# A change to a kernel

A Trainium2 kernel in raw Bass. Each change is traced through the code before it is run; then its result is given, and at the end why.

## The inputs

From the reference program:

~~~python
D_MODEL = 1024
BATCH = 1
SEQ = 512
DEPTH = 2
DEC_BATCH = 1
DEC_SEQ = 32
PAST_LEN = 1024
CHUNK = 64
POOL_WINDOWS = (2, 4, 8, 16)
POOL_GROUPS = len(POOL_WINDOWS)
POOL_WIDTH = D_MODEL // 2
POOL_GD = POOL_WIDTH // POOL_GROUPS
POOL_BUF = max(POOL_WINDOWS) - 1
RET_HEADS = 4
RET_DK = D_MODEL // 8
RET_DV = D_MODEL // 8
RET_WIDTH = RET_HEADS * RET_DV
N_BRANCH = 2
IN_WIDTH = POOL_WIDTH + 4 * RET_WIDTH + N_BRANCH * D_MODEL
D_FF = ((8 * D_MODEL // 3 + 127) // 128) * 128
N_MOD = 9
ROPE_BASE = 10000.0
EPS = 1e-6
kernel_name = "hybrid_pool_retention_streaming_step"
F32 = jnp.float32
_drawn_inputs = setup_inputs
def setup_inputs(seed: int = 0) -> dict:
    key = jax.random.key(seed)
    ks = jax.random.split(key, 24)
    D = D_MODEL
    def nrm(k, shape, s):
        return jax.random.normal(k, shape, jnp.float32) * s
    return {
        "x_prompt": nrm(ks[0], (BATCH, SEQ, D), 1.0),
        "x_sample": nrm(ks[1], (DEC_BATCH, DEC_SEQ, D), 1.0),
        "c_prompt": nrm(ks[2], (BATCH, D), 1.0),
        "c_sample": nrm(ks[3], (DEC_BATCH, D), 1.0),
        "cache_pool": nrm(ks[4], (DEPTH, DEC_BATCH, POOL_BUF, POOL_WIDTH), 1.0),
        "state_ret": nrm(ks[5], (DEPTH, DEC_BATCH, RET_HEADS, RET_DK, RET_DV), 0.3),
        "w_ada": nrm(ks[6], (DEPTH, D, N_MOD * D), 0.5 * D ** -0.5),
        "b_ada": nrm(ks[7], (DEPTH, N_MOD * D), 0.01),
        "norm_g": 1.0 + nrm(ks[8], (DEPTH, 3, D), 0.1),
        "w_up1": nrm(ks[9], (DEPTH, D, 2 * D_FF), D ** -0.5),
        "w_down1": nrm(ks[10], (DEPTH, D_FF, D), D_FF ** -0.5),
        "w_up2": nrm(ks[11], (DEPTH, D, 2 * D_FF), D ** -0.5),
        "w_down2": nrm(ks[12], (DEPTH, D_FF, D), D_FF ** -0.5),
        "w_in": nrm(ks[13], (DEPTH, D, IN_WIDTH), D ** -0.5),
        "pool_map": nrm(ks[14], (DEPTH, POOL_GROUPS, POOL_GD, POOL_GD), POOL_GD ** -0.5),
        "pool_scale": 1.0 + nrm(ks[15], (DEPTH, POOL_WIDTH), 0.1),
        "w_pool_out": nrm(ks[16], (DEPTH, POOL_WIDTH, D), POOL_WIDTH ** -0.5),
        "ret_gn": 1.0 + nrm(ks[17], (DEPTH, RET_WIDTH), 0.1),
        "w_ret_out": nrm(ks[18], (DEPTH, RET_WIDTH, D), RET_WIDTH ** -0.5),
        "w_o": nrm(ks[19], (DEPTH, D, D), D ** -0.5),
        "final_g": 1.0 + nrm(ks[20], (D,), 0.1),
    }
def setup_inputs(seed=0):
    import zlib
    import numpy as np
    out = dict(_drawn_inputs(seed))
    spreads = {}
    factors = {'ret_gn': 3.525}
    for name, (base, spread) in spreads.items():
        noise = np.random.default_rng([zlib.crc32(name.encode()), seed]).standard_normal(out[name].shape)
        drawn = base * np.exp(spread * noise) if base else spread * noise
        out[name] = __import__('jax').numpy.asarray(drawn.astype(out[name].dtype))
    for name, factor in factors.items():
        out[name] = (out[name] * factor).astype(out[name].dtype)
    return out
~~~

## The kernel

This version passes the check below. Parts that the changes do not touch are left out, as marked.

~~~python
from contextlib import ExitStack
import numpy as np
import concourse.bass as bass
from concourse import mybir
ALU = mybir.AluOpType
ACT = mybir.ActivationFunctionType
F32 = mybir.dt.float32
F32R = mybir.dt.float32r
P = 128
D = 1024
TP, TS = 512, 32
T = TP + TS
HT = T // 2
KD = D // P
# ... lines 15 to 20 left out
PW = HALO + TP + HALO + TS
S0 = HALO + TP + HALO
SLOT = 2 * KD * P
# ... lines 24 to 29 left out
JB = TP // P
# ... lines 31 to 34 left out
R_B, R_N, R_PS, R_GN, R_FG, R_ALL = 0, 72, 96, 100, 104, 112
# ... lines 36 to 39 left out
K_ZETA = K_XI + HEADS * TS
K_ZETAS = K_ZETA + HEADS * JB
K_GBLK = K_ZETAS + HEADS
K_INV = K_GBLK + HEADS
K_FOLD = K_INV + GROUPS * 16
K_ALL = K_FOLD + 7 * 32
# ... lines 46 to 52 stand in the diff
       ("win", 3), ("g", 1), ("hi", 0), ("norm", 2), ("mean", 3), ("lo", 0), ("map", 1), ("var", 3), ("hi_side", 1),
       ("state", 3), ("norm", 3), ("gate", 1), ("lo_side", 1), ("ret", 0), ("ret", 1))
W_COLS = {"w": SLOT, "w_map": 2 * P, "hi": SLOT, "lo": SLOT, "hi_side": W_SIDE, "lo_side": W_SIDE}
INNER = {("qk", 2): ("mean", 0), ("pool", 1): ("var", 0), ("qk", 3): ("mean", 1), ("v", 1): ("var", 1),
         ("g", 0): ("mean", 2), ("g", 1): ("var", 2)}
MASKED = (0, TP, 2 * TP - P, 3 * TP - 3 * P, 4 * TP - 6 * P)
SLOTS = {}
for step_ in (("pool", 0), ("qk", 0)) + MID:
    if step_[0] in ("qk", "v", "pool", "map", "g"):
        SLOTS[step_] = len(SLOTS) % 2
def moved(layer, stage):
    first, last = ((4, 16), (16, 24), (24, 36), (36, 36))[2 * layer + stage // 2]
# ... lines 65 to 70 left out
    def at(self, more=0):
        return self.n + more
    def step(self, k=1):
        self.n += k
def halves(ap):
    return ap.rearrange("p (h t) -> p h t", h=2)
def trunk_kernel(nc, x_prompt, x_sample, c_prompt, c_sample, cache_pool, state_ret, w_ada, b_ada,
# ... lines 78 to 81 left out
    with ctx:
        def sb(name, shape, dt=F32, stack=ctx):
            return stack.enter_context(nc.sbuf_tensor(name, [P, *shape], dt))
        def sem(name):
            return ctx.enter_context(nc.semaphore(name))
        x = sb("x", [KD, T])
        sb("before_h_hi", [40])
        h_hi = sb("h_hi", [KD, T], F32R)
        sb("before_h_lo", [32])
        h_lo = sb("h_lo", [KD, T], F32R)
        sb("behind_h", [56])
        raw = [sb(f"raw{p}", [SLOT]) for p in range(2)]
        w_hi = [sb(f"w_hi{p}", [SLOT], F32R) for p in range(2)]
        w_lo = [sb(f"w_lo{p}", [SLOT], F32R) for p in range(2)]
# ... lines 96 to 108 left out
        acted = sb("acted", [2, 2, HT])
# ... lines 110 to 122 left out
        with ExitStack() as st:
            q = sb("q", [HEADS, T], stack=st)
            with ExitStack() as st2:
# ... lines 126 to 128 left out
                with ExitStack() as st3:
# ... lines 130 to 132 left out
                    win = [sb(f"win{n}", [PW], stack=st3) for n in range(2)]
# ... lines 134 to 140 left out
        acc = ctx.enter_context(nc.psum_tensor("acc", [P, 4, 512], F32))
        ps_mod = ctx.enter_context(nc.psum_tensor("ps_mod", [P, 512], F32))
        ps_misc = ctx.enter_context(nc.psum_tensor("ps_misc", [P, 512], F32))
# ... lines 144 to 158 left out
        ada_landed = [sem(f"ada_landed{n}") for n in range(RING)]
        ada_used = sem("ada_used")
        mods_summed = sem("mods_summed")
        parts_ready = sem("parts_ready")
        c_ready = sem("c_ready")
# ... lines 164 to 169 stand in the diff
        row_copied = sem("row_copied")
        rows_turned = sem("rows_turned")
        acted_ok = sem("acted_ok")
        u_ready = sem("u_ready")
# ... lines 174 to 178 left out
        h_rounded = sem("h_rounded")
        h_ready = [sem(f"h_ready{p}") for p in range(2)]
        swapped = sem("swapped")
# ... lines 182 to 200 left out
        side_ready = sem("side_ready")
# ... lines 202 to 210 left out
        dve_step = sem("dve_step")
        def pair_banks(p, columns=HT):
            return acc[:, 2 * p:2 * p + 2, 0:columns]
# ... lines 214 to 220 left out
        def late_square(c, hf):
            return acted[:, c, hf, :]
# ... lines 223 to 225 left out
        def tile_banks(t):
            if t in (0, 2):
                return ps_mod[:, :], ps_misc[:, :]
            p = 0 if t < JB else 1
            return acc[0:rows_of_tile(t), 2 * p, :], acc[0:rows_of_tile(t), 2 * p + 1, :]
# ... lines 231 to 234 left out
        def mod_cols(s, j=0, n=24):
            return ps_mod[:, 48 * s + 2 * j:48 * s + 2 * (j + n)].rearrange("p (j g) -> p j g", g=2)
        first_raw = ada_raw + more_raw
        def first_bank(c):
            return (ps_misc[:, :], ps_sum[:, 0, :], ps_misc[:, :], ps_mod[:, :])[c]
# ... lines 240 to 251 left out
        def tallies(count):
            return [Tally() for _ in range(count)]
        @block.sync
        def _(sp):
            unit, = tallies(1)
            for n, t in enumerate((c_prompt, c_sample)):
                sp.dma_start(c_rows[n * KD:(n + 1) * KD, :], t.rearrange("a (k f) -> (a k) f", f=P)).then_inc(c_landed, 16)
            def load(p, first_part, second_part):
                if unit.n >= 2:
                    sp.wait_ge(w_split, unit.at(-1))
                for dst, src in (first_part, second_part):
                    sp.dma_start(dst, src).then_inc(raw_landed[p], 16)
                unit.step()
            def rows_of(w, layer):
                return w.rearrange("l (k p) n -> p l k n", p=P)[:, layer]
# ... lines 267 to 347 left out
        def _(pool):
            rounded, squared, added = tallies(3)
            def odd_h(q):
# ... lines 351 to 353 left out
                pool.wait_ge(h_rounded, rounded.at())
                pool.tensor_tensor(h_lo[:, kk, own], scaled_x(q), h_hi[:, kk, own].bitcast(F32), ALU.subtract)\
                    .then_inc(h_ready[1], 1)
# ... lines 357 to 394 left out
            def window_sums(g, layer):
# ... lines 396 to 399 left out
                for n in range(g + 1):
                    if n:
                        pool.wait_ge(doubled, layer * 10 + (g * (g + 1) // 2 + n))
                    dst = win[n % 2]
                    pool.tensor_tensor(dst[:, 2 * span - 1:PW], src[:, 2 * span - 1:PW], src[:, span - 1:PW - span],
                                       ALU.add).then_inc(doubled, 1)
                    src, span = dst[:, :], 2 * span
            ada, = tallies(1)
# ... lines 408 to 422 left out
                bring(layer, 2)
                turn(last=layer == DEPTH - 1)
        @block.tensor
        def _(pe):
# ... lines 427 to 432 stand in the diff
                unit.step()
            def take(p):
                pe.wait_ge(acc_free[p], pairs[p].at(1))
            def done(p, ins):
                ins.then_inc(acc_ready[p], 1)
                pairs[p].step()
            def product(out, ws, xs, nk, ready=None, inside={}):
                for kk in range(nk):
                    if kk in inside:
                        inside[kk]()
                    if ready is not None and kk in (0, nk - 1):
                        pe.wait_ge(u_ready, ready + (2 * kk if kk else 2 * nk - 4))
                    for n, (a, b) in enumerate(((0, 0), (0, 1), (1, 0))):
                        last = mm(out, ws(a, kk), xs(b, kk), start=(kk == 0 and n == 0),
                                  stop=(kk == nk - 1 and n == 2))
                return last
            def cols(hf):
                return slice(hf * HT, (hf + 1) * HT)
            def parts(hi, lo, hf):
                return lambda b, kk: (hi, lo)[b][:, kk, cols(hf)]
            def w_view(p, pattern, n, **sizes):
                return [t[p][:, 0:n].rearrange(pattern, **sizes) for t in (w_hi, w_lo)]
            def unit_half(p, hf, bank, follow=False, second=False):
                w = w_view(p, "p (b k n) -> p b k n", SLOT, b=2, k=KD)
# ... lines 457 to 468 stand in the diff
                else:
                    for b in range(2):
                        if second and b:
                            begin_unit()
                        form = product
                        if second and b == 0:
                            pe.wait_ge(w_rounded, unit.at(1))
                            form = second_opens
                        last = form(acc[:, 2 * bank + b, 0:HT], lambda a, kk: w[a][:, b, kk, :],
                                    parts(h_hi, h_lo, hf), KD)
                done(bank, last)
# ... lines 480 to 483 left out
            def high_then_low(out, ws, xs, nk, low_part):
                for n, (a, b) in enumerate(((0, 0), (0, 1), (1, 0))):
# ... lines 486 to 490 left out
            def block_unit(p, place=None, between=None, early=False):
# ... lines 492 to 495 left out
                w = w_view(p, "p (b k n) -> p b k n", SLOT, b=2, k=KD)
                for hf in range(2):
                    take(hf)
                    for b in range(2):
                        operands = (acc[:, 2 * hf + b, 0:HT], lambda a, kk: w[a][:, b, kk, :],
                                    parts(h_hi, h_lo, hf), KD)
                        if early and not hf and not b:
                            last = high_then_low(*operands, begin_unit)
                        else:
                            last = product(*operands)
                    done(hf, last)
                    if place is not None:
                        mods(place[0], place[1] + hf)
                    if hf == 0 and between is not None:
# ... lines 510 to 611 left out
            def turn_tile(t, first, behind):
                banks = tile_banks(t)
# ... lines 614 to 644 left out
            def ffn(todo, last_stage=False):
                for half in range(2):
                    place = half * (2 * HK + KD) - 4
                    for n in range(HK):
                        if half == 0 and n == 0:
                            open_stage()
                            unit_half(1, 1, 1)
# ... lines 652 to 656 left out
                    for n in range(KD):
                        begin_unit()
                        w = w_view((half + 1 + n) % 2, "p (k n) -> p k n", HK * P, k=HK)
                        take(n % 2)
                        for hf in range(2):
# ... lines 662 to 667 left out
                            last = product(acc[:, 2 * (n % 2) + hf, 0:HT], lambda a, kk: w[a][:, kk, :],
                                           parts(u_hi, u_lo, hf), HK,
                                           u_first + hf if n == 0 else None, inside)
                            if half and n == KD - 1 and hf == 0:
                                done(1, last)
                        done(n % 2, last)
                        mods(todo, place + n)
            def scores(hd):
# ... lines 676 to 678 left out
                score(1, ps_misc[:, 0:TP - P])
                score(3, ps_misc[:, TP - P:TP]).then_inc(sc_ready, 1)
                pe.wait_ge(state_ok, heads.at())
                score(0, ps_mod[:, :]).then_inc(sc_ready, 1)
# ... lines 683 to 694 left out
            def values(hd):
# ... lines 696 to 699 left out
                for p in range(2):
                    pe.wait_ge(acc_free[p], v_copied[p])
# ... lines 702 to 711 left out
                for b in range(JB):
                    pe.matmul(ps_mod[:, 0:DK], kz[:, b, :], v[:, b, own], start=(b == 0), stop=(b == JB - 1))
                pe.matmul(ps_mod[:, DK:2 * DK], kz[0:TS, JB, :], v[0:TS, JB, own], start=True, stop=True)\
# ... lines 715 to 717 left out
            def group_sum(kind, hd):
# ... lines 719 to 728 left out
                for hf in range(2):
                    last = pe.matmul(ps_sum[:, hf, 0:HT], const[:, K_ONE:K_ONE + P], src[:, cols(hf)],
                                     start=True, stop=True)
                last.then_inc(group_summed, 1)
            def middle():
                for kind, n in MID:
                    slot = SLOTS.get((kind, n))
# ... lines 736 to 748 stand in the diff
                            for b in range(2):
                                last = pe.matmul(ps_misc[0:HALO, (2 * s + b) * P:(2 * s + b + 1) * P],
                                                 pf[:, b, c0:c0 + HALO], ident, is_transpose=True, start=True,
                                                 stop=True)
                        last.then_inc(tails_t, 1)
                    elif kind == "v":
                        begin_unit()
                        w = w_view(slot, "p (k n) -> p k n", SLOT, k=KD)
                        for t in range(TOK):
                            p = t % 2
                            rows = P if t < JB else TS
                            take(p)
                            done(p, product(acc[0:rows, 2 * p, 0:256],
                                            lambda a, kk: (h_hi, h_lo)[a][:, kk, t * P:t * P + rows],
# ... lines 763 to 766 left out
                    elif kind == "map":
                        begin_unit()
                        w = w_view(slot, "p (g n) -> p g n", 2 * P, g=2)
                        for e in range(2):
# ... lines 771 to 773 left out
                            take(e)
                            for hf in range(2):
                                last = product(acc[:, 2 * e + hf, 0:HT], lambda a, kk: w[a][:, e, :],
                                               lambda b, kk: (yp_hi, yp_lo)[b][:, g, cols(hf)], 1)
                            done(e, last)
                    elif kind == "sc":
# ... lines 780 to 784 left out
                side_t.step(4 + 4)
                for mh in range(2):
                    def gate_out(i):
                        first_out = mh == 0 and i == 0
                        block_unit(0, early=first_out)
                        pe.wait_ge(side_ready, side_t.at(-4 if first_out else 0))
                        begin_unit()
                        w = w_view(1, "p (b k n) -> p b k n", 2 * 4 * P, b=2, k=4)
                        if first_out:
                            for hf in range(2):
                                take(hf)
                                product(acc[:, 2 * hf, 0:HT], lambda a, kk: w[a][:, 0, kk, :], parts(yp_hi, yp_lo, hf), 4)
                            for hf in range(2):
                                for kk in range(4):
                                    if hf == 0:
                                        pe.wait_ge(side_ready, side_t.at(kk - 3))
                                    for n, (a, b) in enumerate(((0, 0), (0, 1), (1, 0))):
                                        last = mm(acc[:, 2 * hf + 1, 0:HT], w[a][:, 1, kk, :],
                                                  (ry_hi, ry_lo)[b][:, kk, cols(hf)],
                                                  start=(kk == 0 and n == 0), stop=(kk == 3 and n == 2))
                                done(hf, last)
                            return
                        for hf in range(2):
                            take(hf)
                            product(acc[:, 2 * hf, 0:HT], lambda a, kk: w[a][:, 0, kk, :], parts(yp_hi, yp_lo, hf), 4)
                            done(hf, product(acc[:, 2 * hf + 1, 0:HT], lambda a, kk: w[a][:, 1, kk, :],
                                             parts(ry_hi, ry_lo, hf), 4))
                    for i in range(4):
                        gate_out(i)
                    side_t.step(8)
                    pe.wait_ge(side_ready, side_t.at(-2))
                    def last_outs(w):
                        for hf in range(2):
                            for p in range(2):
                                take(p)
                                for b in (2 * p, 2 * p + 1):
                                    last = product(acc[:, b, 0:HT], lambda a, kk: w[a][:, kk, b * P:(b + 1) * P],
                                                   parts(m_hi, m_lo, hf), 4)
                                done(p, last)
                                if hf and p == 0:
                                    outs_sum(0)
                    def outs(i):
                        begin_unit()
                        w = w_view(i, "p (k n) -> p k n", SLOT, k=4)
# ... lines 829 to 846 stand in the diff
            pe.wait_ge(rows_copied, 2 * DEPTH)
            pe.wait_ge(row_copied, 2)
            column_sum(0, 0, 1)
            column_sum(1, 0, 1)
# ... lines 851 to 862 left out
        def _(act):
            land0, land1, pair0, pair1, norms, added, scale_t, pf_t, y_t, gated_t, kz_t, heads = tallies(12)
            pairs, lands = (pair0, pair1), (land0, land1)
# ... lines 866 to 869 left out
            for p in range(2):
                act.sem_inc(acc_free[p], 1)
            act.dma_start(const[:, 0:K_COS], consts[:, 0:K_COS]).then_inc(ident_in, 16)
            act.dma_start(x_in[:, 0:JB, :], x_prompt[0].rearrange("(b p) f -> p b f", p=P)).then_inc(x_landed, 16)
# ... lines 874 to 880 stand in the diff
            def rest_of_const():
                act.dma_start(const[:, K_COS:K_ALL], consts[:, K_COS:K_ALL]).then_inc(const_in, 16)
            def split(p, n=SLOT):
                act.wait_ge(raw_landed[p], lands[p].at(1) * 32)
                act.activation(w_hi[p][:, 0:n], raw[p][:, 0:n], ACT.Copy).then_inc(w_rounded, 1)
                lands[p].step()
            def wait_group(p):
                act.wait_ge(acc_ready[p], pairs[p].at(1))
                pairs[p].step()
# ... lines 890 to 896 left out
            def norm_root(hf):
                norms.step()
                act.wait_ge(sums_ready, norms.at())
                act.activation(rstd[:, hf * HT:(hf + 1) * HT], ps_sum[:, hf, 0:HT], ACT.Sqrt, scale=1.0 / D, bias=eps)\
                    .then_inc(root_ok, 1)
            def round_h(s, q):
# ... lines 903 to 906 left out
                for a, b, g in own_spans(half):
                    last = act.activation(h_hi[:, kk, a:b], to[:, a - half * HT:b - half * HT], ACT.Identity,
                                          bias=coef[:, s, 0, kk, g:g + 1], scale=1.0)
                if kk % 2:
                    for a, b, g in own_spans(half):
                        part = to[:, a - half * HT:b - half * HT]
                        last = act.activation(part, part, ACT.Identity, bias=coef[:, s, 0, kk, g:g + 1], scale=1.0)
                last.then_inc(h_rounded, 1)
            def last_square(hf):
                wait_group(1)
                square(KD - 1, (acc_free[1], pair1.at(1)), hf * HT, (hf + 1) * HT)
            def square_pair(c, p, hf):
                wait_group(p)
                act.wait_ge(acc_free[p], pairs[p].at(1))
                to = acted[:, :, hf, :] if c else prod[:, :, hf, :]
# ... lines 922 to 958 left out
            act.activation(c_silu[:, :], ps_mod[:, 0:2 * KD], ACT.Silu).then_inc(c_ok, 1)
            copy_row(0)
            for kk in range(KD):
                pairs[kk % 2].step()
                square(kk, (acc_free[kk % 2], pairs[kk % 2].at(1)))
            act.wait_ge(rows_t, 1)
            for layer in range(DEPTH):
                o = layer * 192
                act.activation(vec_t[:, layer * R_ALL:(layer + 1) * R_ALL], ps_sum[:, 1, o:o + R_ALL], ACT.Copy)\
                    .then_inc(rows_copied, 1)
                act.activation(cache_t[:, layer * R_CACHE:(layer + 1) * R_CACHE],
                               ps_sum[:, 1, o + R_ALL:o + R_ALL + R_CACHE], ACT.Copy).then_inc(rows_copied, 1)
            copy_row(1)
            copy_row(2)
            def down_steps(n, p, last_half):
                wait_group(p)
                if last_half:
                    square(n, (acc_free[p], pairs[p].at(1)))
            def ffn(s, last_stage):
                def swish(p):
                    wait_group(p)
                    act.activation(acted[:, p, 0, :], acc[:, 2 * p, 0:HT], ACT.Silu).then_inc(acted_ok, 1)
# ... lines 981 to 990 stand in the diff
                            swish(1)
                            continue
                        if half == 0 and n == 1:
                            continue
                        if n:
                            split((half + n + 1) % 2, SLOT if n + 1 < HK else W_DOWN)
                        for hf in range(2):
                            swish(hf)
                    split(half, W_DOWN)
                    for n in range(KD - half):
                        if half and n == KD - 2 and not last_stage:
                            wait_group(0)
                            split(0, SLOT)
                            square(n, (acc_free[0], pair0.at(1)))
# ... lines 1005 to 1008 left out
                        if not (half == 1 and last_stage and n >= KD - 2):
                            split((half + 1 + n) % 2, W_DOWN if n + 2 < KD else SLOT)
            def middle():
                def weighted_keys(hd):
                    kz_t.step()
                    act.wait_ge(kt_ready, kz_t.at())
                    for b in range(JB):
                        last = act.activation(kz[:, b, :], ps_sum[:, 0, b * P:(b + 1) * P], ACT.Copy,
                                              scale=const[:, K_ZETA + hd * JB + b:K_ZETA + hd * JB + b + 1])
                    last.then_inc(kz_ok, 1)
                def result(hd):
                    y_t.step()
                    act.wait_ge(y_ready, y_t.at())
                    act.activation(q[:, hd, 0:TP], ps_sum[:, 0, :], ACT.Copy)
                    act.activation(q[:, hd, TP:T], ps_sum[:, 1, 288:288 + TS], ACT.Copy).then_inc(y_copied, 1)
# ... lines 1024 to 1030 left out
                def group_step(kind, n):
                    groups.step()
                    if kind == "mean":
                        act.wait_ge(group_read, groups.at())
                        act.activation(gn_sq[:, :], q[:, n, :], ACT.Square).then_inc(gn_squared, 1)
                    else:
                        act.wait_ge(group_summed, groups.at())
                        act.activation(halves(rstd[:, :]), ps_sum[:, :, 0:HT], ACT.Sqrt, scale=1.0 / DK, bias=eps)\
# ... lines 1039 to 1042 left out
                def swap(hf, p):
                    wait_group(p)
                    z = acted[:, hf, :, :]
                    act.activation(z[64:128], acc[0:64, 2 * p:2 * p + 2, 0:HT], ACT.Copy)
                    act.activation(z[0:64], acc[64:128, 2 * p:2 * p + 2, 0:HT], ACT.Copy).then_inc(swapped, 1)
                def pool_half(hf, p):
                    wait_group(p)
                    if hf == 0:
                        act.activation(pf[:, :, HALO:HALO + HT], pair_banks(p), ACT.Copy).then_inc(acc_free[p], 1)
                    else:
                        act.activation(pf[:, :, HALO + HT:HALO + TP], acc[:, 2 * p:2 * p + 2, 0:TP - HT], ACT.Copy)
                        act.activation(pf[:, :, S0:PW], acc[:, 2 * p:2 * p + 2, TP - HT:HT], ACT.Copy)\
                            .then_inc(acc_free[p], 1)
                for kind, n in MID:
                    if kind == "open":
                        for later in range(KD, 2 * KD):
                            round_h(1, later)
                            if later == KD + 2:
                                act.wait_ge(halo_ready, pf_t.at(1))
                                pool_half(0, 0)
# ... lines 1063 to 1069 stand in the diff
                        for hf in range(2):
                            swap(hf, hf)
                            if hf == 0:
                                inner(kind, n)
                    elif kind == "v":
                        for t in range(TOK):
                            p, rows = t % 2, (P if t < JB else TS)
                            wait_group(p)
                            act.activation(v[0:rows, t, n * 256:(n + 1) * 256], acc[0:rows, 2 * p, 0:256], ACT.Copy)\
                                .then_inc(acc_free[p], 1)
# ... lines 1080 to 1087 left out
                    elif kind == "tail":
                        pf_t.step()
                        act.wait_ge(tails_t, pf_t.at())
                        for s in range(2):
                            last = act.activation(pool_rows[0:HALO, s, n * 256:(n + 1) * 256],
                                                  ps_misc[0:HALO, s * 256:(s + 1) * 256], ACT.Copy)
                        last.then_inc(tails_ok, 1)
                        if n == 1:
                            act.wait_ge(tails_ok, pf_t.at())
                            for s, out in enumerate((pool_prompt, pool_sample)):
                                act.dma_start(out.rearrange("l a t f -> t l (a f)")[:, layer_of[0], :],
                                              pool_rows[0:HALO, s, :]).then_inc(tails_out, 16)
                    elif kind == "map":
                        for e in range(2):
                            wait_group(e)
                            act.activation(halves(map_tile(2 * n + e)), pair_banks(e), ACT.Copy,
                                           scale=vec_t[:, bass.ds(layer_of[0] * R_ALL + (R_PS + 2 * n + e), 1)])\
                                .then_inc(acc_free[e], 1)
                    elif kind == "sc":
# ... lines 1107 to 1113 left out
                    elif kind == "g":
                        for hf in range(2):
# ... lines 1116 to 1119 left out
                            act.activation(acted[:, hf, :, :], pair_banks(hf), ACT.Silu).then_inc(acc_free[hf], 1)
# ... lines 1121 to 1124 left out
                for mh in range(2):
                    def gate_out(i):
                        for hf in range(2):
                            wait_group(hf)
                            act.activation(acted[:, hf, :, :], pair_banks(hf), ACT.Tanh, scale=0.5)\
                                .then_inc(acc_free[hf], 1)
# ... lines 1131 to 1133 left out
                        split(1, W_SIDE if i < 3 else SLOT)
# ... lines 1135 to 1138 left out
                    def outs(i):
# ... lines 1140 to 1142 left out
                        split(i, W_SIDE if i else SLOT)
                        if mh:
                            square(3, (acc_free[1], pair1.at(1)))
# ... lines 1146 to 1165 left out
            def tile_copy(t, parts):
                act.wait_ge(tile_turned, t + 1)
                for b in parts:
                    last = act.activation(tile_out(t)[:, b * 512:(b + 1) * 512], tile_banks(t)[b], ACT.Copy,
                                          scale=rstd[0:rows_of_tile(t), t:t + 1])
# ... lines 1171 to 1187 left out
        def _(dve):
            unit, ada, pair0, pair1, norms, h_t, odd_t, rounded_t, u_t, swap_t, tails, mask_t, sc_t, y_t, \
                heads, sq_t, sums_t, gated_t, steps, chunk, sums = tallies(21)
            pairs = (pair0, pair1)
            groups, = tallies(1)
            def step(ins):
                ins.then_inc(dve_step, 1)
                steps.step()
# ... lines 1196 to 1199 left out
            def cols(hf):
                return slice(hf * HT, (hf + 1) * HT)
            def two_parts(hi, lo, src, done):
                step(dve.tensor_copy(hi, src))
                settled()
                dve.tensor_tensor(lo, src, f(hi), ALU.subtract).then_inc(done, 1)
            def freed(p):
                dve.wait_ge(acc_free[p], pairs[p].at(1))
# ... lines 1208 to 1279 left out
            def update_pair(n, p, hf, s):
                dve.wait_ge(acc_ready[p], pairs[p].at(1))
# ... lines 1282 to 1287 left out
                last.then_inc(acc_free[p], 1)
# ... lines 1289 to 1297 left out
            def make_h(s, half, after=None):
                def scale(q):
# ... lines 1300 to 1305 left out
                if half:
                    dve.wait_ge(h_ready[0], h_t.at())
                scale(q0)
                for q in range(q0, q0 + KD, 2):
                    if q >= 4:
                        dve.wait_ge(h_ready[1], odd_t.at(q // 2 - 1))
                    scale(q + 1)
                    if q + 2 < q0 + KD:
                        if q >= 2:
                            dve.wait_ge(h_ready[0], h_t.at())
                        scale(q + 2)
                    h_t.step()
                    rounded_t.step()
                    dve.wait_ge(h_rounded, rounded_t.at())
                    rounded_t.step()
                    kk = q % KD
                    for a, b, g in own_spans(half):
                        last = dve.scalar_tensor_tensor(h_lo[:, kk, a:b], scaled_x(q)[:, a - half * HT:b - half * HT],
                                                        coef[:, s, 0, kk, g:g + 1], f(h_hi[:, kk, a:b]),
                                                        ALU.add, ALU.subtract)
                    last.then_inc(h_ready[0], 1)
                    if after is not None:
                        after(q)
                if half:
                    odd_t.step(KD)
                    dve.wait_ge(h_ready[1], odd_t.at())
            def half_x(hf, s):
                dve.wait_ge(acc_ready[1], pair1.at(1))
                pair1.step()
                for h, a, b, c, g in PARTS:
                    if h == hf:
                        last = dve.scalar_tensor_tensor(x[:, KD - 1, c:c + b - a], acc[:, 2 + hf, a:b],
                                                        coef[:, s, 2, KD - 1, g:g + 1], x[:, KD - 1, c:c + b - a],
                                                        ALU.mult, ALU.add)
                last.then_inc(acc_free[1], 1)
            def split_second():
                dve.wait_ge(w_rounded, unit.at(1))
                n = SLOT // 2
                dve.tensor_tensor(w_lo[1][:, 0:n], raw[1][:, 0:n], f(w_hi[1][:, 0:n]), ALU.subtract)\
                    .then_inc(second_begun, 1)
                dve.tensor_tensor(w_lo[1][:, n:SLOT], raw[1][:, n:SLOT], f(w_hi[1][:, n:SLOT]), ALU.subtract)\
                    .then_inc(w_split, 1)
                unit.step()
            def turn(s, before=None):
                def second_half(q):
                    if before is not None and q == 0:
                        half_x(1, before)
                if before is not None:
# ... lines 1354 to 1357 left out
                if before is None:
# ... lines 1359 to 1364 left out
                if before is not None:
                    reciprocal_root(1)
                    split_second()
            def update_x(n, p, s):
                dve.wait_ge(acc_ready[p], pairs[p].at(1))
                pairs[p].step()
                for hf, a, b, c, g in PARTS:
                    last = dve.scalar_tensor_tensor(x[:, n, c:c + b - a], acc[:, 2 * p + hf, a:b],
                                                    coef[:, s, 2, n, g:g + 1], x[:, n, c:c + b - a],
                                                    ALU.mult, ALU.add)
                last.then_inc(acc_free[p], 1)
# ... lines 1376 to 1380 left out
            for kk in range(KD):
                p = kk % 2
                dve.wait_ge(acc_ready[p], pairs[p].at(1))
                pairs[p].step()
                dve.tensor_copy(x[:, kk, 0:TP], acc[:, 2 * p, :])
                dve.tensor_copy(x[:, kk, TP:T], acc[:, 2 * p + 1, 0:TS]).then_inc(acc_free[p], 1)
            ada.step(DIRECT)
            def weigh(n, a, b, squared):
                dve.wait_ge(x_squared, squared)
# ... lines 1390 to 1410 stand in the diff
                            split(0)
                            evict(1, 1, 1)
                            continue
                        if half == 0 and n == 1:
                            continue
                        if n:
                            split((half + n + 1) % 2, SLOT if n + 1 < HK else W_DOWN)
                        for hf in range(2):
                            evict(n, hf, hf)
# ... lines 1420 to 1422 left out
                    for n in range(KD - half):
                        update_x(n, n % 2, s)
                        if not (half == 1 and n == KD - 2):
                            split((half + 1 + n) % 2, W_DOWN if n + 2 < KD else SLOT)
# ... lines 1427 to 1436 left out
            def window_means(g, b):
# ... lines 1438 to 1440 left out
                src, other = win[g % 2], win[(g + 1) % 2]
# ... lines 1442 to 1450 left out
            def masks(hd):
# ... lines 1452 to 1459 left out
                mask(1, ps_misc[:, 0:TP - P])
                mask(3, ps_misc[:, TP - P:TP])
                scored()
                mask(0, ps_mod[:, :])
# ... lines 1464 to 1471 left out
            def new_state(hd, layer):
# ... lines 1473 to 1475 left out
                dve.scalar_tensor_tensor(s_new[hd % 2][:, 1, :], s_old[:, hd, :], const[:, K_GBLK + hd:K_GBLK + hd + 1],
                                         ps_mod[:, DK:2 * DK], ALU.mult, ALU.add)
                dve.tensor_copy(s_new[hd % 2][:, 0, :], ps_mod[:, 0:DK]).then_inc(state_ok, 1)
            def group_step(kind, n):
                groups.step()
                if kind == "mean":
                    dve.wait_ge(group_summed, groups.at())
                    y = halves(q[:, n, :])
                    dve.scalar_tensor_tensor(y, ps_sum[:, :, 0:HT], -1.0 / DK, y, ALU.mult, ALU.add)\
                        .then_inc(group_read, 1)
            def inner(kind, n):
# ... lines 1487 to 1506 stand in the diff
                    for b in range(2):
                        last = dve.tensor_copy(pf[:, b, HALO + TP:S0], cache[:, layer, 2 * n + b, :])
                    last.then_inc(halo_ready, 1)
                for kind, n in MID:
                    if kind == "open":
                        halo(0)
                        make_h(1, 1)
                        pair0.step(2)
                        if layer == 0:
# ... lines 1516 to 1522 stand in the diff
                        for hf in range(2):
                            rope(n, hf, hf)
                            if hf == 0:
                                inner(kind, n)
                    elif kind == "v":
                        for t in range(TOK):
                            pairs[t % 2].step()
                        inner(kind, n)
                    elif kind == "pool":
# ... lines 1532 to 1534 left out
                        for p in range(2):
                            pairs[p].step()
                        inner(kind, n)
                    elif kind == "win":
                        window_means(n, n % 2)
                    elif kind == "map":
                        for e in range(2):
                            g = 2 * n + e
                            pairs[e].step()
                            freed(e)
                            two_parts(yp_hi[:, g, :], yp_lo[:, g, :], map_tile(g), side_ready)
                    elif kind == "sc":
# ... lines 1547 to 1551 left out
                    elif kind == "norm":
                        dve.wait_ge(group_read, groups.at())
# ... lines 1554 to 1556 left out
                    elif kind == "g":
                        for hf in range(2):
                            pairs[hf].step()
                        inner(kind, n)
                    elif kind == "gate":
                        settled()
                        for hf in range(2):
                            freed(hf)
                            for b in range(2):
                                hd = 2 * n + b
                                last = dve.scalar_tensor_tensor(q[:, hd, cols(hf)], q[:, hd, cols(hf)],
                                                                vec_t[:, bass.ds(layer * R_ALL + (R_GN + hd), 1)],
                                                                acted[:, hf, b, :], ALU.mult, ALU.mult)
                            last.then_inc(gated, 1)
                            gated_t.step()
                    elif kind == "ret":
                        dve.wait_ge(gated, gated_t.at())
                        for hd in (2 * n, 2 * n + 1):
                            two_parts(ry_hi[:, hd, :], ry_lo[:, hd, :], q[:, hd, :], side_ready)
                for mh in range(2):
                    def gate_out(i):
                        for p in range(2):
                            pairs[p].step()
                        split(0)
                        for hf in range(2):
                            dve.wait_ge(acc_ready[hf], pairs[hf].at(1))
                            pairs[hf].step()
                            dve.scalar_tensor_tensor(prod[:, hf, :, :], acted[:, hf, :, :], 1.0, pair_banks(hf),
                                                     ALU.add, ALU.mult).then_inc(acc_free[hf], 1)
# ... lines 1586 to 1588 left out
                            two_parts(m_hi[:, i, cols(hf)], m_lo[:, i, cols(hf)], prod[:, hf, 0, :], side_ready)
                        split(1, W_SIDE if i < 3 else SLOT)
                    for i in range(4):
                        gate_out(i)
                    def outs(i):
                        for b in range(4):
                            update_x(4 * i + b, b % 2, 1)
                        split(i, W_SIDE if i else SLOT)
# ... lines 1597 to 1673 left out
~~~

## The check

Each version is built for the chip and then run in the instruction-level simulator with its race detector on. The run must end, and the outputs must be finite and agree with the reference within bounds. A version can fail by a data race, a semaphore race, a deadlock, NaN or inf, wrong values, a read of memory that it has not written, or a refusal by the build. The simulator fills memory that was never written with NaN and refuses most reads of bytes that still belong to an earlier tile. The race detector takes semaphore waits and drains, with what follows from them, as order. Queue order serves between TensorE's matmuls and transposes, except in the row-tile case below; on another engine it does not order a compute instruction's write after an earlier compute instruction's read, whatever the distance. It also counts as data races, when nothing orders them, two engines on one PSUM bank and 32-partition quadrant, reads included; two matmuls from different row tiles of one tiling mode into one bank and quadrant; and two Pool instructions in which different Q7 cores both read or both write the same 16 partitions, the cores being counted from each operand's start partition. A wait on an engine's compute instruction covers its earlier compute instructions. Most reads of SBUF or PSUM bytes last written under another tensor's name are refused, padding included.

## Change 1, to the kernel above

~~~diff
--- before.py
+++ after.py
@@ -46,7 +46,7 @@
 RING = 3
 DIRECT = 16
 FIRST_RING = 5
-MID = (("open", 0), ("tail", 0), ("w", 1), ("win", 0), ("qk", 1), ("sc", 0), ("w", 0), ("win", 1),
+MID = (("open", 0), ("w", 1), ("qk", 1), ("tail", 0), ("win", 0), ("sc", 0), ("w", 0), ("win", 1),
        ("v", 0), ("val", 0), ("sc", 1), ("w", 1), ("qk", 2), ("state", 0), ("val", 1), ("w", 0), ("pool", 1), ("sc", 2),
        ("w", 1), ("state", 1), ("norm", 0), ("qk", 3), ("w", 0), ("tail", 1), ("v", 1), ("val", 2), ("sc", 3), ("w_map", 1),
        ("g", 0), ("norm", 1), ("win", 2), ("w", 0), ("state", 2), ("val", 3), ("gate", 0), ("map", 0), ("w_map", 1),
@@ -164,6 +164,8 @@
         ones_ok = sem("ones_ok")
         acc_ready = [sem(f"acc_ready{p}") for p in range(2)]
         acc_free = [sem(f"acc_free{p}") for p in range(2)]
+        side_pair_ready = sem("side_pair_ready")
+        side_pair_free = sem("side_pair_free")
         rows_t = sem("rows_t")
         rows_copied = sem("rows_copied")
         c_ok = sem("c_ok")
@@ -427,6 +429,7 @@
             unit, pair0, pair1, squares, h0, h1, u_t, tails, yp_t, mask_t, y_t, gn_t, side_t, layers, \
                 seconds, added, heads, kz_t, chunks = tallies(19)
             pairs, hs = (pair0, pair1), (h0, h1)
+            rounded_h, side_pair = tallies(2)
             mm = pe.matmul
             def begin_unit():
                 pe.wait_ge(w_split, unit.at(1))
@@ -457,12 +460,15 @@
                 take(bank)
                 if follow:
                     for kk in range(KD):
-                        hs[kk % 2].step()
-                        pe.wait_ge(h_ready[kk % 2], hs[kk % 2].at())
                         if kk == 3 and hf == 0 and block_halves[0]:
                             column_sum(1, 1)
-                        for b in range(2):
-                            for n, (c, d) in enumerate(((0, 0), (0, 1), (1, 0))):
+                        rounded_h.step()
+                        pe.wait_ge(h_rounded, rounded_h.at())
+                        for n, (c, d) in enumerate(((0, 0), (1, 0), (0, 1))):
+                            if n == 2:
+                                hs[kk % 2].step()
+                                pe.wait_ge(h_ready[kk % 2], hs[kk % 2].at())
+                            for b in range(2):
                                 last = mm(acc[:, 2 * bank + b, 0:HT], w[c][:, b, kk, :],
                                           (h_hi, h_lo)[d][:, kk, cols(hf)],
                                           start=(kk == 0 and n == 0), stop=(kk == KD - 1 and n == 2))
@@ -736,13 +742,18 @@
                     if kind == "open":
                         open_stage()
                         pf_full = 0, pair0.at(1)
-                        unit_half(1, 1, 1)
+                        side_pair.step()
+                        w = w_view(1, "p (b k n) -> p b k n", SLOT, b=2, k=KD)
+                        for b, bank in enumerate((ps_mod, ps_misc)):
+                            last = product(bank[:, 0:HT], lambda a, kk: w[a][:, b, kk, :], parts(h_hi, h_lo, 1), KD)
+                        last.then_inc(side_pair_ready, 1)
                     elif kind in ("qk", "g", "pool"):
                         block_unit(slot, between=INNER.get((kind, n)))
                     if kind == "pool":
                         pf_full = 1, pair1.at(1)
                     elif kind == "tail":
                         tails.step()
+                        pe.wait_ge(side_pair_free, side_pair.at())
                         pe.wait_ge(acc_free[pf_full[0]], pf_full[1])
                         pe.wait_ge(masked_ok, mask_t.at())
                         for s, c0 in enumerate((HALO + TP - HALO, PW - HALO)):
@@ -829,18 +840,26 @@
                         if mh and i:
                             last_outs(w)
                             return
-                        for b in range(4):
+                        def rows_of(b, kks):
                             p = b % 2
-                            take(p)
-                            for kk in range(4):
-                                if kk == 3:
-                                    pe.wait_ge(side_ready, side_t.at())
+                            for kk in kks:
                                 for hf in range(2):
                                     for n, (c, d) in enumerate(((0, 0), (0, 1), (1, 0))):
                                         last = mm(acc[:, 2 * p + hf, 0:HT], w[c][:, kk, b * P:(b + 1) * P],
                                                   (m_hi, m_lo)[d][:, kk, cols(hf)],
                                                   start=(kk == 0 and n == 0), stop=(kk == 3 and n == 2))
-                            done(p, last)
+                            if kk == 3:
+                                done(p, last)
+                        for b in range(4):
+                            take(b % 2)
+                            if i == 0 and b < 2:
+                                rows_of(b, (0, 1, 2))
+                                if b:
+                                    pe.wait_ge(side_ready, side_t.at())
+                                    rows_of(0, (3,))
+                                    rows_of(1, (3,))
+                            else:
+                                rows_of(b, range(4))
                     for i in range(2):
                         outs(i)
             pe.wait_ge(ones_ok, 1)
@@ -874,7 +893,7 @@
             act.dma_start(x_in[0:TS, JB, :], x_sample[0]).then_inc(x_landed, 16)
             load_vectors(act, 1, rows_landed)
             layer_of = [0]
-            groups, = tallies(1)
+            groups, side_pairs = tallies(2)
             def copy_row(c):
                 act.wait_ge(ada_used, 4 * (c + 1))
                 act.activation(mod_row[0:2, c, :], first_bank(c)[0:2, :], ACT.Copy).then_inc(row_copied, 1)
@@ -981,10 +1000,9 @@
                 for half in range(2):
                     for n in range(HK):
                         if half == 0 and n == 0:
+                            swish(0)
                             for q in range(KD, 2 * KD):
                                 round_h(s, q)
-                                if q == KD + 2:
-                                    swish(0)
                             swish(1)
                             swish(0)
                             split(0)
@@ -1063,7 +1081,13 @@
                         swap(0, 1)
                         pool_half(1, 0)
                         split(0)
-                        swap(1, 1)
+                        side_pairs.step()
+                        act.wait_ge(side_pair_ready, side_pairs.at())
+                        z = acted[:, 1, :, :]
+                        for b, bank in enumerate((ps_mod, ps_misc)):
+                            act.activation(z[64:128, b], bank[0:64, 0:HT], ACT.Copy)
+                            last = act.activation(z[0:64, b], bank[64:128, 0:HT], ACT.Copy)
+                        last.then_inc(swapped, 1)
                     if kind in ("w", "w_map", "hi", "hi_side"):
                         split(n, W_COLS[kind])
                     if kind == "qk":
@@ -1390,21 +1414,25 @@
                 dve.tensor_scalar(x[:, n, a:b], x[:, n, a:b], vec_t[:, R_FG + n:R_FG + n + 1], None, ALU.mult)\
                     .then_inc(x_final, 1)
             def ffn(s, todo, last_stage):
-                def evict(n, hf, p):
+                def gate_up(p):
                     u_t.step()
                     dve.wait_ge(acted_ok, u_t.at())
                     dve.tensor_tensor(prod[:, p, 0, :], acted[:, p, 0, :], acc[:, 2 * p + 1, 0:HT],
                                       ALU.mult).then_inc(acc_free[p], 1)
                     pairs[p].step()
+                def evict(n, hf, p, begun=False):
+                    if not begun:
+                        gate_up(p)
                     freed(p)
                     two_parts(u_hi[:, n, cols(hf)], u_lo[:, n, cols(hf)], prod[:, p, 0, :], u_ready)
                 def early(q):
                     if q == KD + 2:
-                        evict(0, 0, 0)
+                        evict(0, 0, 0, begun=True)
                 for half in range(2):
                     place = half * (2 * HK + KD) - 4
                     for n in range(HK):
                         if half == 0 and n == 0:
+                            gate_up(0)
                             make_h(s, 1, early)
                             evict(1, 0, 1)
                             evict(0, 1, 0)
@@ -1487,20 +1515,24 @@
                 if (kind, n) in INNER:
                     group_step(*INNER[kind, n])
             def middle(layer):
-                def rope(n, hf, p):
+                def rope(n, hf, p=None):
                     swap_t.step()
                     dve.wait_ge(swapped, swap_t.at())
                     z = acted[:, hf, :, :]
+                    banks = (ps_mod, ps_misc) if p is None else (acc[:, 2 * p, :], acc[:, 2 * p + 1, :])
                     for a, (dst, scale) in enumerate(((q, 1.0), (k, DK ** -0.5))):
-                        step(dve.scalar_tensor_tensor(dst[:, n, cols(hf)], acc[:, 2 * p + a, 0:HT], scale,
+                        step(dve.scalar_tensor_tensor(dst[:, n, cols(hf)], banks[a][:, 0:HT], scale,
                                                       cos[:, cols(hf)], ALU.mult, ALU.mult))
                         step(dve.scalar_tensor_tensor(z[:, a], z[:, a], scale, sin[:, cols(hf)],
                                                       ALU.mult, ALU.mult))
                     settled()
                     for a, dst in enumerate((q, k)):
                         last = dve.tensor_tensor(dst[:, n, cols(hf)], dst[:, n, cols(hf)], z[:, a], ALU.add)
-                    last.then_inc(acc_free[p], 1)
-                    pairs[p].step()
+                    if p is None:
+                        last.then_inc(side_pair_free, 1)
+                    else:
+                        last.then_inc(acc_free[p], 1)
+                        pairs[p].step()
                 def halo(n):
                     step(dve.memset(pf[:, :, 0:HALO], 0.0))
                     cache = cache_t[:, :].rearrange("p (l t g) -> p l g t", l=DEPTH, g=GROUPS)
@@ -1516,7 +1548,7 @@
                             dve.wait_ge(const_in, 16)
                         rope(0, 0, 1)
                         split(0)
-                        rope(0, 1, 1)
+                        rope(0, 1)
                     if kind in ("w", "w_map", "lo", "lo_side"):
                         split(n, W_COLS[kind])
                     if kind == "qk":
~~~

### Trace

1. Hunks, in order.
 - `MID`: `("tail", 0)` and `("win", 0)` move behind `("qk", 1)`.
 - Two new semaphores, `side_pair_ready` and `side_pair_free`.
 - PE: tallies `rounded_h` and `side_pair`; `unit_half(follow=True)` waits `h_rounded` for two products and `h_ready` for the third.
 - PE `open`: the second half of qk 0 goes to `ps_mod`/`ps_misc`; `tail` waits `side_pair_free`.
 - PE `outs`: `rows_of` splits the kk loop for b = 0, 1.
 - ACT: tally `side_pairs`; ffn `swish(0)` moves ahead of the second-half roundings; `swap(1, 1)` becomes four copies from the side banks.
 - DVE: `gate_up(0)` before `make_h(s, 1, early)`; `rope(0, 1)` reads the side banks.

2. `SLOTS` depends only on the order of qk, v, pool, map and g steps. That order is still pool 0, qk 0, qk 1, v 0, so slots stay 0, 1, 0, 1. The `w` steps keep their order too, so raw loads and splits match.

3. Follow loop. `rounded_h` steps once per kk, 8 per half. ACT's `round_h` ends in one `last.then_inc(h_rounded, 1)` per q, 16 per stage. At kk=0 PE waits 1, at kk=3 it waits 4, at the second half's kk=7 it waits 16. For odd kk the incremented instruction is the later rewrite of `to`, and a wait on it covers the earlier `h_hi` write. The test `kk == 3 and hf == 0` shows that follow also serves hf=1, so the count keeps step with the stage.

4. Are the matmul groups still right? Each b has its own bank; `start` falls at kk=0, n=0 and `stop` at kk=7, n=2, the last issued for that bank. The order (0,0),(1,0),(0,1) sums the same three products. `h_lo` is read only at n=2, after the `h_ready` wait. The Trainium skill's PSUM page confines a `first_mm` clear to one bank, so alternating banks is safe.

5. `column_sum(1, 1)` now precedes the kk=3 waits. Could it block a producer of h? PE has passed kk=2. DVE's `half_x(1, before)` runs after q=0, ahead of the q=2 increment PE already saw. ACT's and Pool's roundings of the first half need nothing from PE's kk=3. The function's body is left out; nothing printed makes a cycle.

6. Side product, writers before it. It takes no pair, so who last used `ps_mod` and `ps_misc`? In DVE's printed `open`, only `halo(0)` and `make_h(1, 1)` precede rope, so any coefficient read from `mod_cols` lies in front of `make_h(1, 1)`. PE's second follow half waits `h_ready[0]` from that very `make_h`, which covers DVE's earlier reads. `open_stage` itself is left out, but the product also needs `h_lo` of half 1, as the old `unit_half(1, 1, 1)` did without a wait of its own. `block_unit` in the middle passes no `place`, so no `mods` are shown running here. Layer 1 reaches this through the whole ffn chain.

7. Counts after removing pair 1's second use. PE loses one `take(1)`/`done(1)`, ACT loses one `wait_group(1)`, and DVE's `rope(0, 1)` with p=None skips both `acc_free` and `pairs` step. All three lose one, so `pairs` agree. DVE's `pair0.step(2)` concerns pool only. The side semaphores go 1 in layer 0 and 2 in layer 1 with tallies stepping alike; each has one incrementing engine.

8. ACT copies. `last.then_inc(side_pair_ready, 1)` is on the final ps_misc matmul; MATMULs complete in order by the Trainium skill's TensorE page, so both banks are complete. Shapes are [64, 272] each, fp32, PSUM to SBUF. `swapped` follows all four copies, and DVE's rope waits it, so ACT and DVE do not read one bank together. `z = acted[:, 1]` differs from `rope(0, 0)`'s `acted[:, 0]`. Each rope instruction has at most one PSUM tensor input.

9. Weight slot 1: ACT's `split(1)` at `("w", 1)` comes after its `side_pair_ready` wait, so PE has read `w_hi[1]`. DVE's `w_lo[1]` write waits `w_rounded`, behind that.

10. Is qk 0 complete before scores 0? Formerly qk 1's `take(1)` waited for `rope(0, 1)`; now it waits only for `rope(0, 0)`. The moved tail supplies `pe.wait_ge(side_pair_free, side_pair.at())` ahead of sc 0 on PE. DVE increments that after its last add, itself after every bank read. Thus q, k, ps_mod and ps_misc are all covered.

11. Tail to sc 0: transposes write ps_misc, ACT copies, `score(1, ps_misc...)` overwrites. qk 1 no longer stands between. Was qk 1 the guard? Its takes, in the old code, waited on `pool_half(1, 0)` and `rope(0, 1)`; their ACT predecessors precede the tail copy. Its first unit was `split(0)` of open, also earlier. So qk 1's printed waits never ordered the tail copy, and the guard has to be in the left-out lines of sc or `scores`. Moving tail does not remove it.

12. `pf_full` is set at open and keeps its value through qk 1, since only pool resets it. pf is rewritten at pool 1, much later. ACT and DVE run qk 1 before tail and win alike. PE tail's new wait needs only DVE's `rope(0, 1)`, issued in open: no cycle.

13. FFN early swish. ACT `swish(0)` waits PE's first half, which needs first-half roundings only. DVE `gate_up(0)` waits that swish, then increments `acc_free[0]` and steps. No earlier participant needs `make_h(s, 1)`. `evict(..., begun=True)` waits the increment and splits prod; `u_ready` order stays (0,0), (1,0), (0,1).

14. Is `prod[:, 0, 0, :]` clobbered during `make_h(s, 1)`? `scaled_x` is left out. The waits show two even and two odd buffers. In the old code q=12 was already scaled when prod was written after q=10, so the buffer of q=8 and q=12 was not that slice; a q=10 buffer there is not excluded by this order alone, though regular slot numbering would put 8/12 at (0,0). ACT's old swish at q=10 likewise shows `acted[:, 0, 0]` is not q=10's or q=12's buffer. No fault is established.

15. Second `swish(0)`: it waits PE's second group, which took `acc_free[0]` after `gate_up` read `acted`. The overwrite is ordered.

16. `outs`, i=0: b=0 takes pair 0 and runs kk 0..2, no done; b=1 takes pair 1, runs kk 0..2, waits `side_t.at()`, then kk=3 for both, `done(0)` and `done(1)`. The earlier wait at −2 covers kk 0..2. b=2, 3 run fully and call done once each. The i=1 pass needs no new wait, since i=0 met the full value. `take(1)` needs DVE's gate_out product, which precedes the outs on DVE. `last` is set in every `rows_of` call.

17. Weighing. Counts, banks and waits close. The riskiest access is the overwrite of ps_misc/ps_mod by tail and sc 0, closed by `pe.wait_ge(side_pair_free, side_pair.at())`. Residual doubt lies in left-out lines: `scaled_x`, and the last ps_mod readers. The forecast is a pass.

Verdict before the run: it passes the check (chance of passing: 80 in 100).

### Result

The version failed with a data race.

~~~text
RaceCondition: Single-core race (core 0)
WRITE(acted) without proper synchronization with prior op READ(acted) which is DVE instruction #556, but this WRITE is only synchronized with DVE instructions through #551.
Prior Instruction I-23498 : DVE TensorTensor wait:S[dve_step]>=222 out=[dt.float32@q_set+272:[[2176, 128], [1, 272]]] in=[dt.float32@q_set+272:[[2176, 128], [1, 272]], dt.float32@acted_set+544:[[1088, 128], [1, 272]]] op=AluOpType.add 
Current Instruction I-21033 : ACT Activation wait:S[acc_ready1]>=37 out=[dt.float32@acted_set+70176:[[1088, 64], [1, 544]]] in=[dt.float32@acc_set+1024:[[2048, 64], [512, 2], [1, 272]], 0, 1, 0] func=ActivationFunctionType.Copy 
~~~

## Trying a fix

The current instruction is the ACT copy in `swap(1, 1)`. Element 70176 of its output is partition 64 of `acted[:, 1]` (64 × 1088 + 544), and its input is banks 2 and 3. The `acc_ready1` count of 37 is 4 + 22 + 8 + 1 + 1 + 1, so this is qk 1 of layer 0. DVE #556 is the q add of `rope(0, 1)`, which reads `acted[:, 1, 0]`; the k add follows it. Synchronisation through #551 ends at the `split(0)` before that rope. Before the change, qk 1's `take(1)` waited for `rope(0, 1)` through `acc_free[1]`. Now `rope(0, 1)` raises `side_pair_free`, which PE awaits only at `tail`. ACT must await it before reusing half 1 of `acted`. A wait there delays neither matmul half. Half 0 is guarded by `split(0)` behind `rope(0, 0, 1)`.

~~~diff
--- before.py
+++ after.py
@@ -1061,4 +1061,6 @@
                 def swap(hf, p):
                     wait_group(p)
+                    if hf:
+                        act.wait_ge(side_pair_free, side_pairs.at())
                     z = acted[:, hf, :, :]
                     act.activation(z[64:128], acc[0:64, 2 * p:2 * p + 2, 0:HT], ACT.Copy)
~~~

`side_pairs` is 1 in layer 0 and 2 in layer 1, matching the DVE increments, and the increment stands on the last add, so both adds are covered. DVE's `rope(0, 1)` needs only ACT copies issued in `open`, so no cycle arises. `swap` with hf=1 is called only from qk 1 to 3. The remaining risk is a later fault hidden by this stop, in the moved tail, the `outs` reordering or left-out users of the side banks. Chance of passing: 77 in 100.

The patched version passed the check.

The run confirms that the message is gone and no later fault shows; the patched version was not run on a chip. The patch cures the fault and keeps every part of the change, giving up only the overlap of `swap(1, 1)` with `rope(0, 1)`; in qk 2 and 3 it adds nothing. PE could wait before `block_unit` of qk 1 instead. Half 0's guard rests on left-out `block_unit` lines: likely.

## Why change 1 failed

The deciding rule is the check's: the race detector takes only semaphore waits and drains as order between engines, so ACT's write needs a wait that reaches DVE's last read. The Trainium skill's architecture page says engines run in parallel without a semaphore and calls unsynchronised access a real hazard, so a chip could corrupt q or k; not run.

The trace in hindsight. Step 10 stopped short, though its sentences hold. It saw that "now it waits only for `rope(0, 0)`", then asked only about q, k and the two PSUM banks, and closed with the tail's wait. That tail stands after `qk 1`, too late for its swap.

Step 8 compared `acted[:, 1]` only with `rope(0, 0)`'s half and never with the next writer. Step 7 balanced the counts of the pair, which is right, but did not ask what the dropped increment had ordered. Step 12 tested the new `MID` order for `pf` and for a cycle, not for `acted`.

Printed lines were enough to raise the question: `swap` writes `z = acted[:, hf, :, :]` after `wait_group(p)` alone, and `rope` reads the same `z` up to its last add. Step 17's "Counts, banks and waits close" is therefore false of the waits, and it named the wrong riskiest access; the patched version passed with its residual doubts about `scaled_x` and the last `ps_mod` readers untouched.

To carry over. When a change moves a release from one semaphore to another, list every buffer the old release protected, SBUF scratch as well as PSUM banks. For each, find the next access that conflicts with the released ones, a write after a read, any access after a write, or, in one PSUM bank and 32-partition quadrant, any access by another engine, reads included, and the wait, direct or through another engine, that now orders it after the last of them.
